# A change to a kernel

A Trainium2 kernel in raw Bass. Each change is traced through the code before it is run; then its result is given, and at the end why.

## The inputs

From the reference program:

~~~python
D_MODEL = 1024
BATCH = 1
SEQ = 256
DEPTH = 2
CONV_WIDTH = D_MODEL
CONV_K = 3
POOL_WIDTH = D_MODEL
POOL_GROUPS = 4
POOL_WINDOWS = (2, 4, 8, 16)
N_HEADS = 16
N_KV_HEADS = 4
HEAD_DIM = D_MODEL // N_HEADS
WINDOW = 128
BLOCK = 128
N_BUCKETS = 32
MAX_DISTANCE = 128
N_BRANCHES = 3
D_FF = -(-8 * D_MODEL // (3 * 256)) * 256
EPS = 1e-6
NEG_INF = -1e30
Q_WIDTH = N_HEADS * HEAD_DIM
KV_WIDTH = N_KV_HEADS * HEAD_DIM
IN_SIZES = (CONV_WIDTH, CONV_WIDTH, CONV_WIDTH, POOL_WIDTH, Q_WIDTH, KV_WIDTH, KV_WIDTH,
            D_MODEL, D_MODEL, D_MODEL)
IN_TOTAL = sum(IN_SIZES)
DEPTH_2 = 1
HG_HEADS = 4
HG_HD = 128
HG_WIDTH = HG_HEADS * HG_HD
HG_CHUNK = 64
NSA_HEADS = 8
NSA_KV_HEADS = 2
NSA_HD = 64
NSA_GROUP = NSA_HEADS // NSA_KV_HEADS
NSA_WIDTH = NSA_HEADS * NSA_HD
NSA_KV_WIDTH = NSA_KV_HEADS * NSA_HD
N_BRANCH = 3
CMP_BLOCK = 32
CMP_STRIDE = 16
CMP_HIDDEN = 256
SLC_BLOCK = 64
SLC_TOPK = 16
SLC_Q_CHUNK = 64
WIN = 512
WIN_Q_BLOCK = 128
ROPE_DIM = NSA_HD // 4
def setup_inputs(seed=0):
    out = dict(first_inputs(seed))
    for name, value in second_inputs(seed + 1).items():
        if name != "x":
            out[name + "_2"] = value
    return out
def setup_inputs(seed=0):
    import zlib
    import numpy as np
    out = dict(_drawn_inputs(seed))
    spreads = {}
    factors = {'pool_scale': 4.122,
     'attn_sink': 27.697,
     'g_ffn': 2.9,
     'g_final': 2.683,
     'norm1_g_2': 6.708,
     'hg_norm_g_2': 21.408,
     'q_norm_g_2': 91.269,
     'k_norm_g_2': 29.9,
     'pe_cmp_2': 200.0,
     'norm2_g_2': 19.899,
     'conv_b_2': 20.029}
    for name, (base, spread) in spreads.items():
        noise = np.random.default_rng([zlib.crc32(name.encode()), seed]).standard_normal(out[name].shape)
        drawn = base * np.exp(spread * noise) if base else spread * noise
        out[name] = __import__('jax').numpy.asarray(drawn.astype(out[name].dtype))
    for name, factor in factors.items():
        out[name] = (out[name] * factor).astype(out[name].dtype)
    return out
~~~

## The kernel

This version passes the check below. Parts that the changes do not touch are left out, as marked.

~~~python
from contextlib import ExitStack
import math
import numpy as np
import concourse.bass as bass
from concourse import mybir
F32 = mybir.dt.float32
F32R = mybir.dt.float32r
I32 = mybir.dt.int32
ALU = mybir.AluOpType
ACT = mybir.ActivationFunctionType
AX = mybir.AxisListType
P = 128
T = 256
NT = T // P
D = 1024
KT = D // P
L = 2
H1, KV1, HD = 16, 4, 64
PAIRS1 = H1 // 2
UNITS1 = PAIRS1 * NT
WINDOW = 128
SKEW = 512
SHIFTS = 16
FF = 2816
FJ = FF // T
EPS = 1e-6
NEG = -1e30
CHUNK = 2048
RING = 4
F_MIN = 2.0 ** -63
ROUND = 1.5 * 2.0 ** 23
TWO_PI = (6.28125, float(np.float32(1.934051513671875e-3)), 2 * math.pi - 6.28125 - 1.934051513671875e-3)
PI_LOW = 3.1415925
HG = 4
H2 = 8
NCMP = (T - 32) // 16 + 1
UNITS2 = H2 // 2 * NT
NH2 = 20
LEVELS = [1, 2, 4, 8, 16, 32, 64]
PADW = 16
PW = T + 2 * PADW
LAYER_JOBS = (
# ... lines 43 to 51 left out
NJOBS = len(LAYER_JOBS)
JOB = {job: k for k, job in enumerate(LAYER_JOBS)}
ACT_JOBS = [x for x in LAYER_JOBS if x[0] in ("q", "k", "v", "kd", "c", "u", "ga", "gp", "gt")]
DVE_JOBS = [x for x in LAYER_JOBS if x[0] in ("x", "b", "wa", "wp", "wt", "gate", "up")]
ATT_STEPS = UNITS1 + 3
ATT_AT = {k: i for i, k in enumerate(
# ... lines 58 to 60 left out
NADA = 48
ADA_L = NADA // L
ADA_AT = {k: a for a, k in enumerate([JOB["wo", 1], JOB["wo", 2]] + list(range(JOB["gate", 0], NJOBS)))}
assert len(ADA_AT) == ADA_L
GATES = [("ga", j) for j in range(4)] + [("gp", j) for j in range(4)] + [("gt", j) for j in range(4)] \
    + [("gate", j) for j in range(FJ)]
def ffn_order(first, second):
    out = []
    for j in range(FJ):
        out += [(first, j), (second, j)]
        if j:
            out.append(("down", j - 1))
    return out + [("down", FJ - 1)]
LAYER_CHUNKS = (
# ... lines 75 to 83 left out
LC = {c: i for i, c in enumerate(LAYER_CHUNKS)}
NLC = len(LAYER_CHUNKS)
LAST_BEFORE_NORM = (("wo", 3), ("out", 3))
QUARTERS = {"columns": ((0, 0), (1, 0), (0, 1), (1, 1)), "rows": ((0, 0), (0, 1), (1, 0), (1, 1))}
def last_reads(jobs, chunks, last):
    out = {k: ([], []) for k in range(len(jobs))}
    for k, (name, j) in enumerate(jobs):
        if name in ("gate", "fa") and j >= 2:
            out[k][0].append(chunks["down", j - 2])
        if name == "wp":
            out[k][1].extend([chunks["wp", 0]] if j == 3 else [])
        elif (name, j) in chunks:
            out[k][1].extend([chunks[name, j]] if (name, j) not in LAST_BEFORE_NORM else [])
    out[last] = [chunks["down", FJ - 2]]
    return out
READ_BY = last_reads(LAYER_JOBS, LC, "end")
# ... lines 100 to 108 left out
BC = {c: i for i, c in enumerate(BLOCK2_CHUNKS)}
NCHUNKS = L * NLC + len(BLOCK2_CHUNKS)
# ... lines 111 to 117 left out
BJ = {job: k for k, job in enumerate(BLOCK2_JOBS)}
READ_BY2 = last_reads(BLOCK2_JOBS, BC, "end")
UNSPLIT = [BC["c1k", 0], BC["c1k", 1], BC["c1v", 0], BC["c1v", 1]]
PROJ2 = BJ["hg", 1] + 1
HG_STEPS = 2 + len(LEVELS)
HG_AT = {BJ["hq", 1] + a: i for i, a in enumerate((0, 1, 3, 4, 5, 7, 8, 10, 11))}
assert len(HG_AT) == HG_STEPS and max(HG_AT) < PROJ2 - 1
def columns(widths):
    at, out = 0, {}
    for name, w in widths:
        out[name] = (at, w)
        at += w
    return out, at
PARAMS, NPARAM = columns(
# ... lines 132 to 134 left out
CONSTS, NCONST = columns(
# ... lines 136 to 138 left out
def kernel_body(nc, x_in, stream, ada, params, consts, masks, positions, rel_bias,
                      onehot, inv_count, sink, spread_h, spread_n, bias_rows, c_in, g_final, out):
    with ExitStack() as ctx:
        def sb(name, shape, dt=F32):
            return ctx.enter_context(nc.sbuf_tensor(name, shape, dt))
        def sem(name):
            return ctx.enter_context(nc.semaphore(name))
        ring = sb("ring", [P, RING, CHUNK])
        split = sb("split", [P, 2, 2, CHUNK], F32R)
        x = sb("x", [P, NT, D])
        gain = sb("gain", [P, D])
        h = sb("h", [P, 2, KT, T], F32R)
        feed = sb("feed", [P, 2, KT, T], F32R)
# ... lines 152 to 166 left out
        rel_bias_sb = sb("rel_bias_sb", [33, H1])
        pair_mask = sb("pair_mask", [P, len(LEVELS) + 1, P], I32)
        pos_sb = sb("pos_sb", [P, T], I32)
        ARENA = 19656
        arena = sb("arena", [P, ARENA])
        def carver():
            at = [0]
            def carve(*dims):
                n = math.prod(dims)
                a = arena[:, at[0]:at[0] + n]
                at[0] += n
                assert at[0] <= ARENA, at[0]
                if len(dims) == 2:
                    a = a.rearrange("p (a b) -> p a b", a=dims[0])
                elif len(dims) == 3:
                    a = a.rearrange("p (a b c) -> p a b c", a=dims[0], b=dims[1])
                elif len(dims) == 4:
                    a = a.rearrange("p (a b c d) -> p a b c d", a=dims[0], b=dims[1], c=dims[2])
                return a
# ... lines 186 to 193 left out
        PT = one(2, 2, T)
# ... lines 195 to 201 left out
        ada_ring = one(2, D)
        c_row = one(D)
        onehot_sb = qT.rearrange("p a b -> p (a b)")[0:33, 0:512]
        mx, sm, nm, es, rs, rd = (small[:, 16 + 4 * i:20 + 4 * i].rearrange("p (a b) -> p a b", a=2)
# ... lines 206 to 218 left out
        AT = two(HG, 2, P)
        AO = two(HG, P)
        nqk = two(10, T)
        vcd = two(2, T)
        vn = two(NT, T)
        cosT = two(T)
        sinT = two(T)
        ang = two(T)
        gts = two(NT, 24)
        hid = two(2, 2, 2 * NCMP)
        hidg = two(2, 2 * NCMP)
        hidt = two(2, T)
        kcmp = two(2 * NCMP)
        vcmp = two(2, HD)
        Z = two(2, 8 * 2, 2 * NCMP)
        lbs = two(6, HG)
        fy = arena[:, 8 * HG * T:8 * HG * T + 6 * T].rearrange("p (a b c) -> p a b c", a=3, b=2)
        spread_h_sb = arena[0:HG, 0:HG * P]
        spread_n_sb = arena[0:NH2, HG * P:HG * P + 10 * P]
        rot = arena[:, 3 * HG * T:3 * HG * T + 10 * T].rearrange("p (a b) -> p a b", a=10)
        turned = arena[:, 0:10 * T].rearrange("p (a b) -> p a b", a=10)
        nsq = rot
        rot_flat = rot.rearrange("p a b -> p (a b)")
        S2 = [a.rearrange("p (b h s) -> p b h s", b=2, h=2)
              for a in (rot_flat[:, 0:1024], rot_flat[:, 1024:2048], hv.rearrange("p a b -> p (a b)"))]
        SC = rot_flat[:, 2048:2048 + 6 * NCMP].rearrange("p (u h n) -> p u h n", u=3, h=2)
        PT2 = turned.rearrange("p a b -> p (a b)").rearrange("p (h j t) -> p h j t", h=2, j=5)
        n_std, n_rstd = ang, hidt[:, 0]
        h_std = two(T)
        h_rstd = two(T)
        st = two(3, 6 * 6)
        junk = arena[:, 0:KT * T].rearrange("p (a t) -> p a t", a=4)
        moved = arena[:, D:D + 2 * T].rearrange("p (a t) -> p a t", a=2)
        psum = ctx.enter_context(nc.psum_tensor("psum", [P, 8, 512], F32))
        bank = [psum[:, i, :] for i in range(8)]
        hsig2 = hv2
        mod_dram = nc.dram_tensor("mod_rows", (2, D), F32, kind="Internal").ap()
        bias_dram = nc.dram_tensor("bias_by_distance", (H1 * SHIFTS * (SKEW + 1),), F32, kind="Internal").ap()
        def hid_psum(kv):
            return bank[kv].rearrange("p (a b) -> p a b", a=8)[:, 0:2, 0:2 * NCMP]
        def stat(i, row):
            return st[:, i % 3, 6 * row:6 * row + 6]
        def blocks_of(a, i):
            return a.rearrange("p h (n c m) -> p (h n) c m", c=2, m=2 ** (i - 1))
        def prmc(name, a=0, n=None):
            at, w = PARAMS[name]
            return prm[:, at + a:at + (w if n is None else a + n)]
        def cc(name, a=0, n=None):
            at, w = CONSTS[name]
            return cst[:, at + a:at + (w if n is None else a + n)]
        ident = cc("ident")
        def layer_params(l):
            return prmc("layer", 48 * l, 8), prmc("layer", 48 * l + 8, 8), prmc("layer", 48 * l + 16, 8), \
                prmc("layer", 48 * l + 24, 24)
        w_loaded = [sem(f"w_loaded{i}") for i in range(RING)]
        small_loaded = sem("small_loaded")
        tables_in = sem("tables_in")
        bias_loaded = sem("bias_loaded")
        x_loaded = [sem("x_loaded0"), sem("x_loaded1")]
        first_loaded = sem("first_loaded")
        first_tables = sem("first_tables")
        ada_loaded = [sem("ada_loaded0"), sem("ada_loaded1")]
        bias_psum = sem("bias_psum")
        bias_sb = sem("bias_sb")
        bias_out = sem("bias_out")
        bias_in = sem("bias_in")
        c_loaded = sem("c_loaded")
        c_sig = sem("c_sig")
        g_loaded = sem("g_loaded")
        row_loaded = sem("row_loaded")
        mod_ready = sem("mod_ready")
        mod_out = sem("mod_out")
        x_ready = sem("x_ready")
        sq_ready = sem("sq_ready")
        var_ready = sem("var_ready")
        xs_ready = sem("xs_ready")
        x_turned = sem("x_turned")
        std_ready = sem("std_ready")
        h_ready = sem("h_ready")
        job_done = sem("job_done")
        act_evac = sem("act_evac")
        dve_evac = sem("dve_evac")
        pm_ready = sem("pm_ready")
        merged_ready = sem("merged_ready")
        sig_ready = sem("sig_ready")
        act_ready = sem("act_ready")
        wh_ready = sem("wh_ready")
        wl_ready = sem("wl_ready")
        t_high = sem("t_high")
        yin_ready = sem("yin_ready")
        ao_split = sem("ao_split")
        ng_high = sem("ng_high")
        ng_ready = sem("ng_ready")
        mix_copied = sem("mix_copied")
        hid_copied = sem("hid_copied")
        hid_turned = sem("hid_turned")
        tables_loaded = sem("tables_loaded")
        down_used = sem("down_used")
        s_done = sem("s_done")
        s_read = sem("s_read")
        negmax = sem("negmax")
        exp_done = sem("exp_done")
        p_ready = sem("p_ready")
        pt_done = sem("pt_done")
        pt_copied = sem("pt_copied")
        pv_done = sem("pv_done")
        ao_ready = sem("ao_ready")
        ada_summed = sem("ada_summed")
        dve_step = sem("dve_step")
        hf_ready = sem("hf_ready")
        ln_done = sem("ln_done")
        hcum_ready = sem("hcum_ready")
        hexp_q = sem("hexp_q")
        hdiff = sem("hdiff")
        hexp_k = sem("hexp_k")
        hops_ready = sem("hops_ready")
        level_done = sem("level_done")
        level_read = sem("level_read")
# ... lines 337 to 365 left out
        pt2_copied = sem("pt2_copied")
        pv2_done = sem("pv2_done")
        mix_ready = sem("mix_ready")
        fa_lin = sem("fa_lin")
        fa_read = sem("fa_read")
        fsig = sem("fsig")
        out_ready = sem("out_ready")
        out_done = sem("out_done")
        def act_count(job):
            return ACT_JOBS.index(job) + 1
        def dve_count(job):
            return DVE_JOBS.index(job) + 1
        def release(job, l):
            if job in ACT_JOBS:
                return act_evac, l * len(ACT_JOBS) + act_count(job)
            return dve_evac, l * len(DVE_JOBS) + dve_count(job)
        def release2(job):
            n, j = job
            if n in ("fa", "fv"):
                return fa_read, 2 * j + (n == "fv") + 1
            return act_evac, L * len(ACT_JOBS) + BJ[job] + 1
        def chunk_read(c, l):
            n, j = (LAYER_CHUNKS if l is not L else BLOCK2_CHUNKS)[c]
            if n == "down":
                return down_used, l * FJ + j + 1
            k = (JOB["wp", 3] if n == "wp" else JOB[n, j]) if l is not L else BJ[n, j]
            return job_done, l * NJOBS + k + 1
        def x_quarter(q):
            return x[:, q[0], q[1] * 2 * T:(q[1] + 1) * 2 * T]
        def reader_of_gate(i, l):
            n, j = GATES[i]
            if n == "ga":
                return dve_evac, l * len(DVE_JOBS) + dve_count(("wa", j))
            if n == "gp":
                return dve_evac, l * len(DVE_JOBS) + dve_count(("wp", j))
            if n == "gt":
                return dve_evac, l * len(DVE_JOBS) + dve_count(("wt", j))
            return dve_evac, l * len(DVE_JOBS) + dve_count(("gate", j))
        block = ctx.enter_context(nc.Block())
        @block.sync
        def _(sp):
            at_, w_ = CONSTS["ident"]
            n_ = L * 48
            assert PARAMS["layer"] == (0, n_) and at_ == 0
            sp.dma_start(x[:, 0, :], x_in[0:P, :]).then_inc(x_loaded[0], 16)
            sp.dma_start(cst[:, 0:w_], consts[:, 0:w_]).then_inc(first_tables, 16)
            sp.dma_start(x[:, 1, :], x_in[P:T, :]).then_inc(x_loaded[1], 16)
            sp.dma_start(prm[:, 0:n_], params[:, 0:n_]).then_inc(first_tables, 16)
            sp.dma_start(ring[:, 0, 0:CHUNK // 2], stream[0][:, 0:CHUNK // 2]).then_inc(first_loaded, 16)
            sp.dma_start(ring[:, 0, CHUNK // 2:CHUNK], stream[0][:, CHUNK // 2:CHUNK]).then_inc(w_loaded[0], 16)
            for s in (1, 2):
                sp.dma_start(ring[:, s, :], stream[s]).then_inc(w_loaded[s], 16)
            sp.dma_start(cst[:, w_:NCONST], consts[:, w_:NCONST]).then_inc(tables_in, 16)
            sp.dma_start(prm[:, n_:NPARAM], params[:, n_:NPARAM]).then_inc(tables_in, 16)
            for dst, src in ((sinks[:, :], sink.partition_broadcast(P)),
                             (invc[:, :], inv_count.partition_broadcast(P))):
                sp.dma_start(dst, src).then_inc(small_loaded, 16)
            sp.dma_start(ring[:, 3, :], stream[3]).then_inc(w_loaded[3], 16)
            for dst, src in ((pos_sb[:, :], positions.rearrange("a t -> (a t)").partition_broadcast(P)),
                             (pair_mask[:, :, :], masks)):
                sp.dma_start(dst, src).then_inc(small_loaded, 16)
            sp.dma_start(c_row, c_in.partition_broadcast(P)).then_inc(c_loaded, 16)
            sp.dma_start(gain[:, :], g_final.partition_broadcast(P)).then_inc(g_loaded, 16)
            with sp.Fori(1, NCHUNKS // RING) as it:
                for s in range(RING):
                    src = stream[it * RING + s]
                    sp.wait_ge(wl_ready, it * (2 * RING) + 2 * (s + 1 - RING))
                    sp.dma_start(ring[:, s, :], src).then_inc(w_loaded[s], 16)
            for g in range(NCHUNKS - NCHUNKS % RING, NCHUNKS):
                sp.wait_ge(wl_ready, 2 * (g - RING + 1))
                sp.dma_start(ring[:, g % RING, :], stream[g]).then_inc(w_loaded[g % RING], 16)
            for i, q in enumerate(QUARTERS["rows"]):
                sp.wait_ge(out_ready, i + 1)
                sp.dma_start(out[q[0] * P:(q[0] + 1) * P, q[1] * 2 * T:(q[1] + 1) * 2 * T], x_quarter(q)) \
                    .then_inc(out_done, 16)
            sp.wait_ge(out_done, 64)
        @block.gpsimd
        def _(pool):
            pool.wait_ge(bias_sb, 1)
            by_distance = S1.rearrange("p u h s -> p (u h s)")[0:H1, 0:SKEW]
            pool.dma_start(bias_dram.rearrange("(h q n) -> h q n", h=H1, q=SHIFTS)[:, :, 0:SKEW],
                           by_distance.unsqueeze(1).broadcast_to([H1, SHIFTS, SKEW])).then_inc(bias_out, 16)
            pool.wait_ge(bias_out, 16)
            for q0 in range(0, P, SHIFTS):
                pool.dma_start(bias_t[q0:q0 + SHIFTS], bass.AP(bias_dram.tensor, P - 1 - q0, [
                    [SKEW, SHIFTS], [SHIFTS * (SKEW + 1), H1], [1, 3 * P]])).then_inc(bias_in, 16)
            pool.wait_ge(c_sig, 2)
            for a in range(NADA):
                if a >= 2:
                    pool.wait_ge(ada_summed, a - 1)
                pool.dma_start(ada_ring[:, a % 2, :], ada[a]).then_inc(ada_loaded[a % 2], 16)
            pool.wait_ge(mod_ready, 1)
            for i in range(2):
                pool.dma_start(mod_dram[i].rearrange("(f p) -> p f", p=P), mod[:, 24 * i + 16:24 * i + 24],
                               allow_slow_non_contiguous=True) \
                    .then_inc(mod_out, 16)
            pool.wait_ge(mod_out, 32)
            for i in range(2):
                pool.wait_ge(x_ready, 24 + 4 * i)
                pool.dma_start(gain[:, :], mod_dram[i].partition_broadcast(P)).then_inc(row_loaded, 16)
        @block.tensor
        def _(pe):
            def chunk(c, w, part):
                return split[:, c % 2, part, :].rearrange("p (k n) -> p k n", n=w)
            def split_wait(c, l, half):
                pe.wait_ge(wl_ready, (l * NLC + c) * 2 + half + 1)
            def turn_x(n, b0):
                if n == 0:
                    pe.wait_ge(first_tables, 32)
                for i in range(NT):
                    for kt in range(KT):
                        if kt % 4 == 0:
                            pe.wait_ge(xs_ready, 4 * n + 2 * i + kt // 4 + 1)
                        mm = pe.transpose(bank[(b0 + kt) % 8][:, i * P:(i + 1) * P], xs[:, i, kt * P:(kt + 1) * P], ident)
                        if i == NT - 1:
                            mm.then_inc(x_turned, 1)
            def product(out_, a, b, first, last):
                pe.matmul(out_, a[0], b[0], start=first, stop=False)
                pe.matmul(out_, a[0], b[1], start=False, stop=False)
                return pe.matmul(out_, a[1], b[0], start=False, stop=last)
            def project(b, c, l, rhs, ready={}, at=0, kts=KT):
                w = [chunk(c, T, part) for part in range(2)]
                for m in range(2):
                    for k in range(kts):
                        if m == 0 and k % 4 == 0:
                            split_wait(c, l, 1 if kts < KT else k // 4)
                        if m == 0 and k in ready:
                            pe.wait_ge(*ready[k])
                        mm = product(bank[b][:, m * T:(m + 1) * T],
                                     [w[i][:, at + k, m * P:(m + 1) * P] for i in range(2)],
                                     [rhs[:, i, at + k, :] for i in range(2)], k == 0, k == kts - 1)
                return mm
            def project_rows(c, l, lhs, j, ready={}):
                n, k0 = j // 2, j % 2 * 4
                w = [chunk(c, 2 * T, part) for part in range(2)]
                for i in range(NT):
                    for k in range(4):
                        if i == 0 and k % 2 == 0:
                            split_wait(c, l, k // 2)
                        if i == 0 and k0 + k in ready:
                            pe.wait_ge(*ready[k0 + k])
                        mm = product(bank[row_bank[n][i]], [lhs[:, part, k0 + k, i * P:(i + 1) * P] for part in range(2)],
                                     [w[part][:, k, :] for part in range(2)], k0 + k == 0, k0 + k == KT - 1)
                return mm
            def pairs_of(semaphore, base):
                return {2 * j: (semaphore, base + j + 1) for j in range(KT // 2)}
            def each_of(semaphore, base):
                return {k: (semaphore, base + k + 1) for k in range(KT)}
            def duplicate(b, tile):
                for m in range(2):
                    mm = pe.matmul(bank[b][:, m * T:(m + 1) * T], cc("dup", m * P, P), stage[:, tile, :],
                                   start=True, stop=True)
                return mm
            def project_tokens(b, w, n=T, c=None, l=None):
                for m in range(NT):
                    for k in range(KT):
                        if c is not None and m == 0 and k % 4 == 0:
                            split_wait(c, l, k // 4)
                        mm = product(bank[b][:, m * T:m * T + n], [h[:, i, k, m * P:(m + 1) * P] for i in range(2)],
                                     [w[i][:, k, :] for i in range(2)], k == 0, k == KT - 1)
                return mm
            def down(c, j, l):
                w = [chunk(c, D, part) for part in range(2)]
                for i in range(NT):
                    for k in range(2):
                        if i == 0:
                            split_wait(c, l, k)
                        for n in range(2):
                            mm = product(bank[4 + 2 * i + n],
                                         [feed[:, part, 2 * (j % 2) + k, i * P:(i + 1) * P] for part in range(2)],
                                         [w[part][:, k, n * 2 * T:(n + 1) * 2 * T] for part in range(2)],
                                         j + k == 0, j == FJ - 1 and k == 1)
                return mm
# ... lines 539 to 542 left out
                def scores(i):
                    p, n = divmod(i, NT)
                    if i == 0:
                        pe.wait_ge(act_evac, l * len(ACT_JOBS) + act_count(("kd", 1)))
                    if i >= 1:
                        pe.wait_ge(s_read, l * UNITS1 + i)
                    for hh in range(2):
                        mm = pe.matmul(bank[4 + hh][:, 0:T],
                                       qT[hh * HD:(hh + 1) * HD, p, n * P:(n + 1) * P],
                                       kd[hh * HD:(hh + 1) * HD, p // 2, :], start=True, stop=True)
                    mm.then_inc(s_done, 1)
                def turn(i):
                    if i == 0:
                        pe.wait_ge(tables_in, 32)
                    pe.wait_ge(p_ready, l * UNITS1 + i + 1)
                    if i >= 1:
                        pe.wait_ge(pt_copied, l * UNITS1 + i)
                    for hh in range(2):
                        for s in range(2):
                            mm = pe.transpose(bank[6][:, (2 * hh + s) * P:(2 * hh + s + 1) * P],
                                              S1[:, i % 2, hh, s * P:(s + 1) * P], ident)
                    mm.then_inc(pt_done, 1)
                def values(p):
                    pe.wait_ge(pt_copied, l * UNITS1 + 2 * p + 2)
                    if p >= 1:
                        pe.wait_ge(ao_ready, l * PAIRS1 + p)
                    for hh in range(2):
                        for s in range(2):
                            mm = pe.matmul(bank[7][hh * HD:(hh + 1) * HD, 0:T],
                                           v1[:, s, p // 2 * HD:(p // 2 + 1) * HD], PT[:, hh, s, :],
                                           start=(s == 0), stop=(s == 1))
                    mm.then_inc(pv_done, 1)
# ... lines 575 to 789 left out
        def _(act):
            for dst, src in ((rel_bias_sb[0:32, :], rel_bias), (rel_bias_sb[32:33, :], bias_rows), (onehot_sb, onehot)):
                act.dma_start(dst, src).then_inc(bias_loaded, 16)
            def high_half(c, half):
                n = slice(half * CHUNK // 2, (half + 1) * CHUNK // 2)
                act.copy(split[:, c % 2, 0, n], ring[:, c % RING, n]).then_inc(wh_ready, 1)
            def split_high(c, l, first=False):
                act.wait_ge(w_loaded[c % RING], (l * (NLC // RING) + c // RING + 1) * 16)
                if not first:
                    act.wait_ge(*chunk_read(c - 2, l))
                for half in range(2):
                    high_half(c, half)
# ... lines 802 to 816 left out
            def high_part(n, b0, g, shift=None, kts=range(KT)):
                for kt in kts:
                    act.wait_ge(x_turned, 8 * n + kt + 1)
                    src = bank[(b0 + kt) % 8][:, 0:T]
                    if shift is None:
                        act.activation(h[:, 0, kt, :], src, ACT.Copy, scale=g[:, kt:kt + 1]).then_inc(t_high, 1)
                    else:
                        if kt >= 2:
                            act.wait_ge(h_ready, 8 * n + kt - 1)
                        act.activation(moved[:, kt % 2, :], src, ACT.Identity, bias=shift[:, kt:kt + 1],
                                       scale=g[:, kt:kt + 1]).then_inc(t_high, 1)
            act.wait_ge(x_ready, 4)
            def halves(b):
                return bank[b].rearrange("p (a b) -> p a b", a=2)
            for l in range(L):
# ... lines 832 to 844 left out
                def exps(i):
                    act.wait_ge(negmax, l * UNITS1 + i + 1)
                    for hh in range(2):
                        act.activation(S1[:, i % 2, hh, :], S1[:, i % 2, hh, :], ACT.Exp,
                                       bias=nm[:, i % 2, hh:hh + 1], accum_out=rs[:, i % 2, hh:hh + 1])
                    act.activation(es[:, i % 2, :], sm[:, i % 2, :], ACT.Exp).then_inc(exp_done, 1)
                def copy_turned(i):
                    p, n = divmod(i, NT)
                    act.wait_ge(pt_done, l * UNITS1 + i + 1)
                    if p >= 1 and n == 0:
                        act.wait_ge(pv_done, l * PAIRS1 + p)
                    act.copy(PT.rearrange("p h s t -> p (h s) t")[:, :, n * P:(n + 1) * P],
                             bank[6].rearrange("p (a b) -> p a b", a=4)).then_inc(pt_copied, 1)
                def copy_values(p):
                    act.wait_ge(pv_done, l * PAIRS1 + p + 1)
                    act.copy(qT[:, p, :], bank[7][:, 0:T]).then_inc(ao_ready, 1)
                for k, (name, j) in enumerate(LAYER_JOBS):
# ... lines 862 to 868 left out
                    if (l, name, j) == (0, "ga", 0):
                        act.wait_ge(c_loaded, 16)
                        act.activation(ada_ring[:, 0, :], c_row, ACT.Sigmoid).then_inc(c_sig, 1)
                        act.wait_ge(tables_in, 32)
                        act.copy(w_ng[:, 0, :], prmc("w_ng")).then_inc(ng_high, 1)
# ... lines 874 to 918 left out
            def level_exps(i):
                if i == 0:
                    act.wait_ge(hf_ready, 1)
                    act.activation(hcum, hsig, ACT.Ln).then_inc(ln_done, 1)
                    return
                act.wait_ge(hcum_ready, i)
                if i == 1:
                    act.wait_ge(ln_done, 1)
                act.activation(blocks_of(hE, i)[:, :, 1, :], blocks_of(hcum, i)[:, :, 1, :], ACT.Exp).then_inc(hexp_q, 1)
                act.wait_ge(hdiff, i)
                act.activation(blocks_of(hF, i)[:, :, 0, :], blocks_of(hF, i)[:, :, 0, :], ACT.Exp).then_inc(hexp_k, 1)
# ... lines 930 to 962 left out
            act.wait_ge(hops_ready, HG_STEPS)
            for dst, src in ((spread_h_sb, spread_h), (spread_n_sb, spread_n)):
                act.dma_start(dst, src).then_inc(tables_loaded, 16)
            act.wait_ge(act_evac, L * len(ACT_JOBS) + PROJ2)
            act.wait_ge(level_done, HG_STEPS)
# ... lines 968 to 988 left out
            def exps2(i):
                n, K = i % NT, P * (i % NT + 1)
                act.wait_ge(negmax2, i + 1)
                for br in range(3):
                    for hh in range(2):
                        a = SC[:, i % 3, hh, :] if br == 0 else S2[i % 3][:, br - 1, hh, 0:K]
                        e = act.activation(a, a, ACT.Exp, bias=stat(i, 1)[:, 2 * br + hh:2 * br + hh + 1],
                                           accum_out=stat(i, 2)[:, 2 * br + hh:2 * br + hh + 1])
                e.then_inc(exp2, 1)
            def copy_mix(p):
                act.wait_ge(pv2_done, p + 1)
                act.copy(hE[:, p, :], bank[7][:, 0:T]).then_inc(mix_copied, 1)
# ... lines 1001 to 1003 left out
            for i in range(UNITS2):
# ... lines 1005 to 1011 left out
                for hh in range(2):
                    dst = PT2[:, hh, 0:4, n * P:(n + 1) * P].rearrange("p (b s) t -> p b s t", b=2)
                    act.copy(dst[:, :, 0:n + 1, :], src[:, hh, :, 0:n + 1, :])
                act.copy(PT2[0:NCMP, :, 4, n * P:(n + 1) * P],
                         bank[2][0:NCMP, 0:2 * P].rearrange("p (h t) -> p h t", h=2)).then_inc(pt2_copied, 1)
# ... lines 1017 to 1044 left out
        def _(dve):
            steps = [0]
            def link(ins):
                steps[0] += 1
                ins.then_inc(dve_step, 1)
                dve.wait_ge(dve_step, steps[0])
            def stt(out_, a, s, b, op0=ALU.mult, op1=ALU.add):
                return dve.scalar_tensor_tensor(out_, a, s, b, op0, op1)
            def halves(b):
                return bank[b].rearrange("p (a b) -> p a b", a=2)
            def low(out_, value, high):
                return dve.tensor_tensor(out_, value, high.bitcast(F32), ALU.subtract)
            def split_low(c, l, half_=None):
                for half in range(2) if half_ is None else (half_,):
                    n = slice(half * CHUNK // 2, (half + 1) * CHUNK // 2)
                    dve.wait_ge(wh_ready, (l * NLC + c) * 2 + half + 1)
                    low(split[:, c % 2, 1, n], ring[:, c % RING, n], split[:, c % 2, 0, n]).then_inc(wl_ready, 1)
            def split_value(dst, at, value):
                link(dve.tensor_copy(dst[:, 0, at], value))
                return low(dst[:, 1, at], value, dst[:, 0, at])
            dve.memset(eps_col, EPS).then_inc(x_ready, 1)
            dve.memset(padded, 0.0).then_inc(x_ready, 1)
            dve.memset(small[:, 57:58], 0.0).then_inc(x_ready, 1)
            dve.memset(small[:, 58:59], 0.0).then_inc(x_ready, 1)
            dve.wait_ge(x_ready, 4)
            def rms(k, order):
                for i in range(NT):
                    dve.wait_ge(sq_ready, 4 * k + max(a for a in range(4) if QUARTERS[order][a][0] == i) + 1)
                    dve.tensor_tensor(var[:, i:i + 1], sum_sq[:, i, 0:1], sum_sq[:, i, 1:2], ALU.add).then_inc(var_ready, 1)
            def scaled(k, n):
                for i in range(NT):
                    dve.wait_ge(std_ready, 2 * k + i + 1)
                    link(dve.reciprocal(inv_dev[:, i:i + 1], dev[:, i:i + 1]))
                    for a in range(2):
                        part = slice(a * 2 * T, (a + 1) * 2 * T)
                        dve.tensor_scalar(xs[:, i, part], x[:, i, part], inv_dev[:, i:i + 1], None, ALU.mult).then_inc(xs_ready, 1)
            def low_part(n, b0, g, shift=None, kts=range(KT)):
                for kt in kts:
                    dve.wait_ge(t_high, 8 * n + kt + 1)
                    if shift is None:
                        stt(h[:, 1, kt, :], bank[(b0 + kt) % 8][:, 0:T], g[:, kt:kt + 1], h[:, 0, kt, :].bitcast(F32),
                            op1=ALU.subtract).then_inc(h_ready, 1)
                    else:
                        split_value(h, slice(kt, kt + 1), moved[:, kt % 2:kt % 2 + 1, :]).then_inc(h_ready, 1)
            def normalise(k, n, b0, order, g, shift=None):
                rms(k, order)
                scaled(k, n)
                low_part(n, b0, g, shift)
            for l in range(L):
                g_mix, g_ffn, p_scale, conv_w = layer_params(l)
                sink_sb = sinks[:, l * H1:(l + 1) * H1]
                if l == 0:
                    rms(0, "rows")
                    scaled(0, 0)
                    split_low(0, 0, 0)
                    dve.wait_ge(first_tables, 32)
                    low_part(0, 0, g_mix, kts=range(0, 4))
                    split_low(0, 0, 1)
                    low_part(0, 0, g_mix, kts=range(4, KT))
                else:
                    normalise(2 * l, 2 * l, 0, "rows", g_mix)
                split_low(1, l)
                def softmax_in(i):
                    p, n = divmod(i, NT)
                    u = i % 2
                    dve.wait_ge(s_done, l * UNITS1 + i + 1)
                    if i >= 2:
                        dve.wait_ge(pt_done, l * UNITS1 + i - 1)
                    if i == 0:
                        dve.wait_ge(bias_in, 16 * (P // SHIFTS))
                        dve.wait_ge(small_loaded, 64)
                    k0 = P * (1 - n)
                    stt(S1[:, u], psum[:, 4:6, 0:T], HD ** -0.5, bias_t[:, 2 * p:2 * p + 2, k0:k0 + T]).then_inc(s_read, 1)
                    dve.wait_ge(s_read, l * UNITS1 + i + 1)
                    link(dve.tensor_reduce(mx[:, u, :], S1[:, u], AX.X, ALU.max))
                    link(dve.tensor_tensor(mx[:, u, :], mx[:, u, :], sink_sb[:, 2 * p:2 * p + 2], ALU.max))
                    dve.tensor_tensor(sm[:, u, :], sink_sb[:, 2 * p:2 * p + 2], mx[:, u, :], ALU.subtract)
                    dve.tensor_scalar(nm[:, u, :], mx[:, u, :], -1.0, None, ALU.mult).then_inc(negmax, 1)
                def softmax_out(i):
                    u = i % 2
                    dve.wait_ge(exp_done, l * UNITS1 + i + 1)
                    link(dve.tensor_tensor(rd[:, u, :], rs[:, u, :], es[:, u, :], ALU.add))
                    link(dve.reciprocal(rd[:, u, :], rd[:, u, :]))
                    for hh in range(2):
                        ins = dve.tensor_scalar(S1[:, u, hh, :], S1[:, u, hh, :], rd[:, u, hh:hh + 1], None, ALU.mult)
                    ins.then_inc(p_ready, 1)
                for k, (name, j) in enumerate(LAYER_JOBS):
                    if 1 <= ATT_AT.get(k, ATT_STEPS) <= UNITS1:
                        softmax_out(ATT_AT[k] - 1)
                    if (name, j) == ("gate", 0):
                        normalise(2 * l + 1, 2 * l + 1, k % 4, "columns", g_ffn)
                        split_low(LC["wo", 3] + 2, l)
                    for c in READ_BY[k][0]:
                        split_low(c + 2, l)
                    src = halves(k % 4)
                    pair = slice(2 * j, 2 * j + 2)
                    if (l, name, j) == (0, "ga", 0):
                        dve.wait_ge(c_sig, 1)
                        dve.tensor_tensor(c_row, c_row, ada_ring[:, 0, :], ALU.mult).then_inc(c_sig, 1)
                        dve.wait_ge(ng_high, 1)
                        low(w_ng[:, 1, :], prmc("w_ng"), w_ng[:, 0, :]).then_inc(ng_ready, 1)
                        dve.wait_ge(ng_ready, 1)
                    if name in ("x", "b", "wa", "wp", "wt", "wo", "up"):
                        dve.wait_ge(job_done, l * NJOBS + k + 1)
                    if (name, j) == ("x", 0):
                        link(dve.memset(upad, 0.0))
                    if name == "x":
                        dve.wait_ge(act_evac, l * len(ACT_JOBS) + act_count(("c", j)))
                        dve.tensor_tensor(upad[:, :, 1:1 + T], src, stage, ALU.mult).then_inc(dve_evac, 1)
                        dve.wait_ge(dve_evac, l * len(DVE_JOBS) + dve_count(("x", j)))
                        for tap in range(3):
                            for m in range(2):
                                w = conv_w[:, 8 * tap + 2 * j + m:8 * tap + 2 * j + m + 1]
                                u_ = upad[:, m, tap:tap + T]
                                if tap == 0:
                                    ins = dve.tensor_scalar(y1[:, m, :], u_, w, None, ALU.mult)
                                else:
                                    ins = stt(y1[:, m, :], u_, w, y1[:, m, :])
                                if m:
                                    link(ins)
                    elif name == "b":
                        if j >= 1:
                            dve.wait_ge(yin_ready, l * 4 + j)
                        dve.tensor_tensor(tmp, src, y1, ALU.mult).then_inc(dve_evac, 1)
                        dve.wait_ge(dve_evac, l * len(DVE_JOBS) + dve_count(("b", j)))
                        split_value(feed, pair, tmp).then_inc(yin_ready, 1)
                    elif name == "u":
                        dve.wait_ge(act_evac, l * len(ACT_JOBS) + act_count(("u", j)))
                        if j >= 1:
# ... lines 1174 to 1214 left out
                        dve.wait_ge(dve_evac, l * len(DVE_JOBS) + dve_count(("wt", j)))
                        link(dve.tensor_tensor(merged[:, pair, :], merged[:, pair, :], tmp, ALU.add))
                        split_value(h, pair, merged[:, pair, :]).then_inc(merged_ready, 1)
                    elif name == "wo":
                        if j % 2:
                            for i in range(NT):
                                b = JOB["wt", j - 1 + i] % 4
                                dve.tensor_tensor(x_quarter((i, j // 2)), x_quarter((i, j // 2)), bank[b], ALU.add) \
                                    .then_inc(x_ready, 1)
                    elif name == "gate":
                        dve.wait_ge(sig_ready, l * FJ + j + 1)
                        i = GATES.index((name, j))
                        if j >= 1:
                            dve.wait_ge(act_ready, l * FJ + j)
                        dve.tensor_tensor(tmp, src, sig[:, i % 4], ALU.mult).then_inc(dve_evac, 1)
                    elif name == "up":
                        dve.wait_ge(dve_evac, l * len(DVE_JOBS) + dve_count(("gate", j)))
                        dve.tensor_tensor(tmp, tmp, src, ALU.mult).then_inc(dve_evac, 1)
                        dve.wait_ge(dve_evac, l * len(DVE_JOBS) + dve_count(("up", j)))
                        if j >= 2:
                            dve.wait_ge(down_used, l * FJ + j - 1)
                        split_value(feed, slice(2 * (j % 2), 2 * (j % 2) + 2), tmp).then_inc(act_ready, 1)
                    for c in READ_BY[k][1]:
                        split_low(c + 2, l)
                    if ATT_AT.get(k, ATT_STEPS) <= UNITS1:
                        i = ATT_AT[k]
                        if i < UNITS1:
                            softmax_in(i)
                    if k in ADA_AT:
                        a = ADA_AT[k]
                        dve.wait_ge(ada_loaded[a % 2], (l * (ADA_L // 2) + a // 2 + 1) * 16)
                        w = ada_ring[:, a % 2, :]
                        dve.scalar_tensor_tensor(w, w, 1.0, c_row, ALU.mult, ALU.mult, accum_out=mod_l[:, a:a + 1]) \
                            .then_inc(ada_summed, 1)
                split_low(READ_BY["end"][0] + 2, l)
                dve.wait_ge(ada_summed, (l + 1) * ADA_L)
                link(dve.tensor_copy(mod[:, l * ADA_L:(l + 1) * ADA_L], mod_l[:, :]))
                dve.wait_ge(down_used, l * FJ + FJ)
                for i, q in enumerate(QUARTERS["rows"]):
                    dve.tensor_tensor(x_quarter(q), x_quarter(q), bank[4 + i], ALU.add).then_inc(x_ready, 1)
            rms(4, "rows")
            dve.wait_ge(g_loaded, 16)
            for i in range(NT):
                dve.wait_ge(std_ready, 2 * 4 + i + 1)
                link(dve.reciprocal(inv_dev[:, i:i + 1], dev[:, i:i + 1]))
                for a in range(2):
                    q = x_quarter((i, a))
                    stt(q, q, inv_dev[:, i:i + 1], gain[:, a * 2 * T:(a + 1) * 2 * T], op1=ALU.mult).then_inc(x_ready, 1)
            rms(5, "rows")
            dve.tensor_tensor(mod[:, :], mod[:, :], prmc("b_ada"), ALU.add).then_inc(mod_ready, 1)
            dve.wait_ge(mod_ready, 1)
            for i, name in ((0, "norm1"), (1, "norm2")):
                link(stt(gmod[:, i, :], mod[:, 24 * i + 8:24 * i + 16], 1.0, prmc(name), op0=ALU.add, op1=ALU.mult))
            dve.sem_inc(mod_ready, 1)
            scaled(5, 4)
            low_part(4, 0, gmod[:, 0, :], mod[:, 0:8])
            split_low(1, L)
            dve.wait_ge(job_done, L * NJOBS)
            link(dve.tensor_copy(ang, pos_sb[:, :]))
            link(dve.tensor_scalar(ang, ang, cc("inv_freq"), None, ALU.mult))
            turns = fy[:, 0, 0, :]
            link(dve.tensor_scalar(turns, ang, 1.0 / (2 * math.pi), ROUND, ALU.mult, ALU.add))
            link(dve.tensor_scalar(turns, turns, ROUND, None, ALU.subtract))
            for i, part in enumerate(TWO_PI):
                link(stt(ang, turns, -part, ang))
            link(dve.tensor_scalar(ang, ang, PI_LOW, -PI_LOW, ALU.min, ALU.max))
            dve.sem_inc(ang_ready, 1)
            lb0, lb1 = prmc("lb", 0, HG), prmc("lb", HG, HG)
            link(dve.tensor_tensor(lbs[:, 0, :], lb0, lb1, ALU.max))
            dve.tensor_tensor(lbs[:, 1, :], lb0, lbs[:, 0, :], ALU.subtract)
            link(dve.tensor_tensor(lbs[:, 2, :], lb1, lbs[:, 0, :], ALU.subtract))
            dve.sem_inc(lb_in, 1)
            dve.wait_ge(lb_exp, 1)
            link(dve.tensor_tensor(lbs[:, 3, :], lbs[:, 1, :], lbs[:, 2, :], ALU.add))
            link(dve.reciprocal(lbs[:, 3, :], lbs[:, 3, :]))
            dve.tensor_tensor(lbs[:, 4, :], lbs[:, 1, :], lbs[:, 3, :], ALU.mult)
            link(dve.tensor_tensor(lbs[:, 5, :], lbs[:, 2, :], lbs[:, 3, :], ALU.mult))
            dve.memset(AT, 0.0)
            dve.memset(hkh, 0.0)
            dve.wait_ge(trig, 1)
            link(dve.tensor_tensor(cosT, cosT, cosT, ALU.mult))
            link(dve.tensor_scalar(cosT, cosT, -2.0, 1.0, ALU.mult, ALU.add))
            level_psum = psum[:, 4:6, :].rearrange("p a (b t) -> p (a b) t", b=4)
            def level_read_(i):
                dve.wait_ge(level_done, i + 1)
                if i < HG_STEPS - 1:
                    ins = dve.copy_predicated(AT.rearrange("p h m t -> p (h m) t"),
                                              pair_mask[:, i:i + 1, :].broadcast_to([P, 2 * HG, P]), level_psum)
                else:
                    ins = dve.tensor_copy(AO, level_psum.rearrange("p (h m) t -> p h m t", m=2)[:, :, 0, :])
                ins.then_inc(level_read, 1)
            def level_operands(i):
                if i == 0:
                    dve.wait_ge(act_evac, L * len(ACT_JOBS) + BJ["hq", 1] + 1)
                    for hd in range(HG):
                        dve.tensor_scalar(hk[:, hd, :], hk[:, hd, :], lbs[:, 5, hd:hd + 1], None, ALU.mult)
                        ins = dve.tensor_scalar(hsig[:, hd, :], hsig[:, hd, :], lbs[:, 5, hd:hd + 1],
                                                lbs[:, 4, hd:hd + 1], ALU.mult, ALU.add)
                    link(ins)
                    dve.tensor_scalar(hsig, hsig, F_MIN, None, ALU.max).then_inc(hf_ready, 1)
                    dve.tensor_tensor(hq, hq, hqh, ALU.mult).then_inc(hops_ready, 1)
                    dve.wait_ge(hops_ready, 1)
                    dve.wait_ge(ln_done, 1)
                    dve.sem_inc(hcum_ready, 1)
                    return
                m = 2 ** (i - 1)
                pairs = blocks_of(hcum, i)
                block_end = pairs[:, :, 0, m - 1:m].broadcast_to([P, HG * T // (2 * m), m])
                dve.tensor_tensor(blocks_of(hF, i)[:, :, 0, :], block_end, pairs[:, :, 0, :], ALU.subtract) \
                    .then_inc(hdiff, 1)
                if i >= 2:
                    dve.wait_ge(level_done, i)
                dve.wait_ge(hexp_q, i)
                dve.tensor_tensor(blocks_of(hqh, i)[:, :, 1, :], blocks_of(hq, i)[:, :, 1, :],
                                  blocks_of(hE, i)[:, :, 1, :], ALU.mult)
                if i < HG_STEPS - 1:
                    dve.wait_ge(hdiff, i)
# ... lines 1332 to 1417 left out
            def split_mix(p):
                dve.wait_ge(mix_copied, p + 1)
                split_value(feed, slice(HG + p, HG + p + 1), hE[:, p:p + 1, :]).then_inc(mix_ready, 1)
# ... lines 1421 to 1431 left out
            for k, (name, j) in enumerate(BLOCK2_JOBS):
# ... lines 1433 to 1435 left out
                if name == "out":
                    dve.wait_ge(job_done, L * NJOBS + k + 1)
                    if j % 2:
                        dve.wait_ge(row_loaded, 16)
                        for i in range(NT):
                            q, b = (i, j // 2), JOB["wt", j - 1 + i] % 4
                            half = gain[:, q[1] * 2 * T:(q[1] + 1) * 2 * T]
                            link(dve.tensor_tensor(bank[b], bank[b], half, ALU.mult))
                            dve.tensor_tensor(x_quarter(q), x_quarter(q), bank[b], ALU.add).then_inc(x_ready, 1)
# ... lines 1445 to 1473 left out
            for i, q in enumerate(QUARTERS["rows"]):
                half = gain[:, q[1] * 2 * T:(q[1] + 1) * 2 * T]
                link(dve.tensor_tensor(bank[4 + i], bank[4 + i], half, ALU.mult))
                dve.tensor_tensor(x_quarter(q), x_quarter(q), bank[4 + i], ALU.add).then_inc(out_ready, 1)
def t5_bucket(rel, buckets=32, far=128):
    half = buckets // 2
    exact = half // 2
    n = np.abs(rel)
    nf = np.maximum(n, 1).astype(np.float32)
    large = exact + (np.log(nf / np.float32(exact)) / np.float32(math.log(far / exact))
                     * np.float32(half - exact)).astype(np.int32)
    return np.where(rel > 0, half, 0) + np.where(n < exact, n, np.minimum(large, half - 1))
def shape_constants():
    c = np.zeros((P, NCONST), np.float32)
    def put(name, a):
        at, w = CONSTS[name]
        c[:, at:at + w] = a
# ... lines 1491 to 1512 left out
    put("inv_freq", np.tile(col, 2)[:, None])
# ... lines 1514 to 1527 left out
    for i in range(10):
        spread_n[2 * i, i, 0:HD] = 1.0
        spread_n[2 * i + 1, i, HD:P] = 1.0
    masks = np.zeros((P, len(LEVELS) + 1, P), np.int32)
    masks[:, 0] = np.eye(P)
    for i, m in enumerate(LEVELS):
        masks[:, i + 1] = (r[:, None] // (2 * m) == r[None] // (2 * m)) & (r[:, None] // m % 2 == 0) \
            & (r[None] // m % 2 == 1)
    rel = np.arange(512) - (T - 1)
# ... lines 1537 to 1544 left out
    ends = np.concatenate([count[:, 0:8], count[:, T - 8:T]], 1)
    return dict(consts=c, masks=masks, onehot=onehot, inv_count=(np.float32(1.0) / ends).reshape(-1),
                spread_h=spread_h.reshape(HG, -1), spread_n=spread_n.reshape(NH2, -1),
                bias_rows=np.full((1, H1), NEG, np.float32))
def by_columns(w, c0, n):
    return list(w[:, c0:c0 + n].reshape(KT, P, n // T, T).transpose(2, 1, 0, 3).reshape(n // T, P, CHUNK))
def by_rows(w):
    return list(w.reshape(FJ, 2, P, D).transpose(0, 2, 1, 3).reshape(FJ, P, CHUNK))
def by_quarters(w):
    return list(w.reshape(2, 4, P, 2, 2 * T).transpose(3, 0, 2, 1, 4).reshape(4, P, CHUNK))
# ... lines 1555 to 1570 left out
    def side(*cs):
        return by_columns(np.concatenate([w[:, c:c + n] for c, n in cs], 1), 0, T)
    def twice(c):
        return side((c, HD), (c, HD), (c + HD, HD), (c + HD, HD))
# ... lines 1575 to 1584 left out
def by_rows_cmp(w):
    return list(w.reshape(2, 8, P, T).transpose(0, 2, 1, 3).reshape(2, P, CHUNK))
def lay_out_params(a):
    out = np.empty((P, NPARAM), np.float32)
    def put(name, v, at=0):
        c, _ = PARAMS[name]
        out[:, c + at:c + at + v.shape[1]] = v
    def cols(v):
        return v.reshape(-1, P).T
# ... lines 1594 to 1613 left out
def kernel(**inputs):
# ... lines 1615 to 1617 left out
    arrays = dict(
        x_in=a["x"][0], stream=lay_out_stream(a), ada=a["w_ada_2"][0].T.reshape(NADA, P, D), params=lay_out_params(a),
        c_in=a["c_2"].reshape(-1), g_final=a["g_final"],
        positions=a["positions_2"], rel_bias=a["rel_bias"], sink=a["attn_sink"].reshape(-1),
        **shape_constants())
    names = ("x_in", "stream", "ada", "params", "consts", "masks", "positions", "rel_bias", "onehot",
             "inv_count", "sink", "spread_h", "spread_n", "bias_rows", "c_in", "g_final")
    nc = bacc.Bacc("TRN2", target_bir_lowering=False, num_devices=1)
    arrays = {n: np.ascontiguousarray(arrays[n]) for n in names}
    args = [nc.dram_tensor(n, arrays[n].shape, mybir.dt.from_np(arrays[n].dtype), kind="ExternalInput").ap()
            for n in names]
    out = nc.dram_tensor("out", (T, D), F32, kind="ExternalOutput").ap()
# ... lines 1630 to 1633 left out
~~~

## The check

Each version is built for the chip and then run in the instruction-level simulator with its race detector on. The run must end, and the outputs must be finite and agree with the reference within bounds. A version can fail by a data race, a semaphore race, a deadlock, NaN or inf, wrong values, a read of memory that it has not written, or a refusal by the build. The simulator fills memory that was never written with NaN and refuses most reads of bytes that still belong to an earlier tile. The race detector takes semaphore waits and drains, with what follows from them, as order. Queue order serves between TensorE's matmuls and transposes, except in the row-tile case below; on another engine it does not order a compute instruction's write after an earlier compute instruction's read, whatever the distance. It also counts as data races, when nothing orders them, two engines on one PSUM bank and 32-partition quadrant, reads included; two matmuls from different row tiles of one tiling mode into one bank and quadrant; and two Pool instructions in which different Q7 cores both read or both write the same 16 partitions, the cores being counted from each operand's start partition. A wait on an engine's compute instruction covers its earlier compute instructions. Most reads of SBUF or PSUM bytes last written under another tensor's name are refused, padding included.

## Change 1, to the kernel above

~~~diff
--- before.py
+++ after.py
@@ -275,6 +275,7 @@
         tables_in = sem("tables_in")
         bias_loaded = sem("bias_loaded")
         x_loaded = [sem("x_loaded0"), sem("x_loaded1")]
+        block2_loaded = sem("block2_loaded")
         first_loaded = sem("first_loaded")
         first_tables = sem("first_tables")
         ada_loaded = [sem("ada_loaded0"), sem("ada_loaded1")]
@@ -421,11 +422,6 @@
                              (invc[:, :], inv_count.partition_broadcast(P))):
                 sp.dma_start(dst, src).then_inc(small_loaded, 16)
             sp.dma_start(ring[:, 3, :], stream[3]).then_inc(w_loaded[3], 16)
-            for dst, src in ((pos_sb[:, :], positions.rearrange("a t -> (a t)").partition_broadcast(P)),
-                             (pair_mask[:, :, :], masks)):
-                sp.dma_start(dst, src).then_inc(small_loaded, 16)
-            sp.dma_start(c_row, c_in.partition_broadcast(P)).then_inc(c_loaded, 16)
-            sp.dma_start(gain[:, :], g_final.partition_broadcast(P)).then_inc(g_loaded, 16)
             with sp.Fori(1, NCHUNKS // RING) as it:
                 for s in range(RING):
                     src = stream[it * RING + s]
@@ -447,8 +443,16 @@
                            by_distance.unsqueeze(1).broadcast_to([H1, SHIFTS, SKEW])).then_inc(bias_out, 16)
             pool.wait_ge(bias_out, 16)
             for q0 in range(0, P, SHIFTS):
+                if q0 >= 2 * SHIFTS:
+                    pool.wait_ge(bias_in, 16 * (q0 // SHIFTS - 1))
                 pool.dma_start(bias_t[q0:q0 + SHIFTS], bass.AP(bias_dram.tensor, P - 1 - q0, [
                     [SKEW, SHIFTS], [SHIFTS * (SKEW + 1), H1], [1, 3 * P]])).then_inc(bias_in, 16)
+            pool.wait_ge(bias_in, 16 * (P // SHIFTS))
+            pool.dma_start(c_row, c_in.partition_broadcast(P)).then_inc(c_loaded, 16)
+            for dst, src in ((pos_sb[:, :], positions.rearrange("a t -> (a t)").partition_broadcast(P)),
+                             (pair_mask[:, :, :], masks)):
+                pool.dma_start(dst, src).then_inc(block2_loaded, 16)
+            pool.dma_start(gain[:, :], g_final.partition_broadcast(P)).then_inc(g_loaded, 16)
             pool.wait_ge(c_sig, 2)
             for a in range(NADA):
                 if a >= 2:
@@ -1112,7 +1116,7 @@
                         dve.wait_ge(pt_done, l * UNITS1 + i - 1)
                     if i == 0:
                         dve.wait_ge(bias_in, 16 * (P // SHIFTS))
-                        dve.wait_ge(small_loaded, 64)
+                        dve.wait_ge(small_loaded, 32)
                     k0 = P * (1 - n)
                     stt(S1[:, u], psum[:, 4:6, 0:T], HD ** -0.5, bias_t[:, 2 * p:2 * p + 2, k0:k0 + T]).then_inc(s_read, 1)
                     dve.wait_ge(s_read, l * UNITS1 + i + 1)
@@ -1270,6 +1274,7 @@
             low_part(4, 0, gmod[:, 0, :], mod[:, 0:8])
             split_low(1, L)
             dve.wait_ge(job_done, L * NJOBS)
+            dve.wait_ge(block2_loaded, 32)
             link(dve.tensor_copy(ang, pos_sb[:, :]))
             link(dve.tensor_scalar(ang, ang, cc("inv_freq"), None, ALU.mult))
             turns = fy[:, 0, 0, :]
~~~

### Trace

1. The hunks in order.
- Hunk 1 adds the semaphore `block2_loaded`.
- Hunk 2 removes four SP DMAs (`pos_sb`, `pair_mask`, `c_row`, `gain`). Their increments were `small_loaded` twice, `c_loaded` once and `g_loaded` once.
- Hunk 3, on the Pool queue, adds waits on `bias_in` inside the eight-trip `bias_t` load loop and a full `bias_in` wait after it. It then issues the four DMAs there, with `block2_loaded` counting `pos_sb` and `pair_mask`.
- Hunk 4 lowers the `small_loaded` wait in `softmax_in` from 64 to 32.
- Hunk 5 adds `dve.wait_ge(block2_loaded, 32)` before `pos_sb` is read.

2. Hunk 1, the name. `block2_loaded` is incremented by two Pool DMAs of 16 each, so its final value is 32. The only printed wait is for 32, which is the full total. That wait can pass only when both DMAs have landed, so no mix of increments is possible.

3. Hunk 2, what remains on SP. `small_loaded` is now incremented only by `sinks` and `invc`, giving 32. Is a waiter left at 64? The one printed wait is in `softmax_in`, now 32. The reader of `invc` in the "u" job is left out, and no verdict is taken from it. No SP wait went with the removed block, and the refills still wait on `wl_ready`: at it=1, s=0 the value is 8 + 2*(1-4) = 2, the two halves of chunk 0. The refill is unaffected.

4. Hunk 3, the loop by hand. P is 128 and SHIFTS is 16, so q0 takes 0, 16, ..., 112.
- q0=0: no wait; DMA 0 is issued with `.then_inc(bias_in, 16)`.
- q0=16: `q0 >= 2 * SHIFTS` is false; DMA 1 is issued on the same semaphore.
- q0=32: the wait is `bias_in >= 16 * (2 - 1)` = 16. At this moment DMA 0 and DMA 1 are both outstanding, and their total is 32.
- q0=64: the wait is 16*(4-1) = 48, with DMAs 0 to 3 issued, total 64.
- q0=112: the wait is 16*(7-1) = 96, with DMAs 0 to 6 issued, total 112.
Every one of these six waits is 16 below the total already issued.

5. Which increments meet the wait for 16 at q0=32? The intended one is DMA 0's. Nothing orders DMA 1 after DMA 0, because no wait stands between the two issues. The Trainium skill's DMA page states that the engines finish independently, each posting +1, and that with two DMAs in flight on one semaphore a count can be filled by the later DMA's early completions. Being on the same queue does not order their completion. So 16 may be DMA 0 whole, DMA 1 whole, or a mixture.

6. Does a later condition make the first wait harmless? The destinations `bias_t[q0:q0 + SHIFTS]` are disjoint across trips and the source `bias_dram` is only read, after `bias_out` reached 16. No data depends on which DMA the partial wait covered, so neither a data race nor a wrong value follows. The ambiguity stays on the semaphore itself: different increments can meet the wait. The final `pool.wait_ge(bias_in, 128)` covers all eight, but it comes after the six partial waits and cannot order them.

7. A comparison inside the kernel. `ada_loaded[a % 2]` keeps a separate semaphore for each of its two outstanding loads, and `w_loaded[s]` one per ring slot. `mod_out` is waited at 32, its full total, and `out_done` at 64, its full total. Before the change `bias_in` was waited only at 128. The six new waits are the first printed ones on partial counts of overlapping DMAs.

8. The Pool DMAs after the loop. `c_row` is written by the broadcast with `c_loaded` += 16; ScalarE waits for 16 before reading `c_row`, and VectorE's multiply waits for `c_sig` 1. The Pool `ada_ring` loads wait for `c_sig` 2, so ScalarE's temporary in `ada_ring[:, 0, :]` is already consumed. Where `c_row` lies against other arena tensors rests on `carver`, which is partly left out.

9. Is there a cycle? ScalarE at ("ga", 0) needs `c_loaded`; Pool issues that load only after `bias_sb` and the bias round trip. A cycle would need `bias_sb` to be incremented behind ("ga", 0) on ScalarE, or behind something waiting for it. The incrementing line is left out. `onehot_sb` aliases `qT`, which suggests the bias table is made before the "q" jobs, but the left-out job order does not allow a finding.

10. `gain` on Pool. The `g_final` load increments `g_loaded`. VectorE waits for 16, reads `gain`, and its four final-norm writes bring `x_ready` to the range Pool awaits with `24 + 4 * i`. Values by hand: 4 memsets, then per layer 4 from "wo" and 4 from the end give 4 + 16 = 20, and the final norm makes 24. The first row load therefore follows those `gain` reads. The second waits for 28, after the four "out" additions. That path closes.

11. Hunks 4 and 5. `softmax_in` at i=0 reads `sinks`, covered by the full 32. `pos_sb` is read by `tensor_copy` directly after the new wait. `copy_predicated` reads `pair_mask` in `level_read_`, and VectorE's printed `level_read_` definition stands after the same wait. Both are DRAM-to-SBUF plain copies without a cast, legal from Pool, and both are written under their own names.

12. Weighing. The deadlock question in step 9 stays unproven on the printed lines, and the data accesses in steps 8, 10 and 11 close where printed. The fault of steps 4 and 5 is met on every run once Pool reaches q0=32: a wait for 16 with two unordered 16-increment DMAs outstanding. The forecast is that the detector reports a semaphore race on `bias_in`, early in the Pool program.

Verdict before the run: it fails with a semaphore race (chance of passing: 12 in 100).

### Result

The version failed with a semaphore race.

~~~text
SemaphoreRace: Pool (I-129) waits for semaphore $117 bias_in >= 16, which can be met by Pool (I-126) (incremented it to 16) and also by Pool (I-127) (incremented it to 32): on hardware the wait may pass after either.
~~~

## Trying a fix

Steps 4 and 5 found this fault. I-129 is Pool's wait for `bias_in` >= 16 at q0=32; I-126 and I-127 are the loads at q0=0 and q0=16, still in flight together. A repair must wait only for the full issued total; waiting before each pair does that.

~~~diff
--- before.py
+++ after.py
@@ -444,6 +444,6 @@
             pool.wait_ge(bias_out, 16)
             for q0 in range(0, P, SHIFTS):
-                if q0 >= 2 * SHIFTS:
-                    pool.wait_ge(bias_in, 16 * (q0 // SHIFTS - 1))
+                if q0 > 0 and q0 % (2 * SHIFTS) == 0:
+                    pool.wait_ge(bias_in, 16 * (q0 // SHIFTS))
                 pool.dma_start(bias_t[q0:q0 + SHIFTS], bass.AP(bias_dram.tensor, P - 1 - q0, [
                     [SKEW, SHIFTS], [SHIFTS * (SKEW + 1), H1], [1, 3 * P]])).then_inc(bias_in, 16)
~~~

Waits now stand at q0=32, 64 and 96 for 32, 64 and 96, each the whole total issued so far, and later increments are ordered after them. At most two loads stay in flight, and both final waits for 128 hold. What remains is a fault hidden in left-out lines: a `small_loaded` wait still at 64, or a producer of `bias_sb` behind `c_loaded`. Neither is suggested by printed lines, so a pass is more likely. Chance of passing: 80 in 100.

The patched version passed the check.

The run confirms that the waits at 32, 64 and 96 leave no race, and that the moved loads pass with them; it was not run on a chip. The patch cures the fault but gives up an overlap: q0=32 now waits for both earlier loads. "A repair must wait only for the full issued total" is too narrow: a partial count is safe where the uncounted increments are ordered after the counted ones.

## Why change 1 failed

The deciding rule, which the checker's message applies to the loads at q0=0 and q0=16, is that increments ordered neither after a wait nor after those it counts must not be able to meet it. Before the change the total of 128 was the only printed count awaited on `bias_in`.

On a chip the early passing would likely spoil no data (not run): the partial waits only throttled issue, and the readers wait for the full 128.

The trace in hindsight. Steps 4 and 5 decided it. Step 4 says "Every one of these six waits is 16 below the total already issued." At q0=48, 80 and 96, which it does not list, the waits are 32, 64 and 80 against 48, 80 and 96 issued, so the statement holds on recount. The patched version keeps the Pool placement, and its pass settles, for this check, the doubts of steps 8 and 9 about `c_row` and a cycle, and the unseen reader of `invc` in step 3, all of which rested on left-out lines.

To carry over. When a change adds a throttling wait between DMAs that share one semaphore, check at each trip whether more than one issued, unordered DMA could bring the awaited count. The wait is safe where every increment that it does not count is ordered after the wait or after the increments that it counts; a wait for the full total issued so far is one way to have that.
